# A change to a kernel

A Trainium2 kernel in Tile. Each change is traced through the code before it is run; then its result is given, and at the end why.

## The inputs

From the reference program:

~~~python
D_MODEL = 1024
BATCH = 1
SEQ = 128
DEPTH = 2
DEC_BATCH = 1
DEC_SEQ = 512
PAST_LEN = 128
GRID_W = 64
HEAD_DIM = 64
D_FF = 2816
N_MOD = 9
W_POOL = D_MODEL // 2
W_CONV = D_MODEL - W_POOL
POOL_WINDOWS = (2, 4, 8, 16)
N_POOL_GROUPS = len(POOL_WINDOWS)
POOL_G = W_POOL // N_POOL_GROUPS
CONV_K = 3
W_NAT = D_MODEL // 2
W_DIFF = D_MODEL - W_NAT
H_NAT = W_NAT // HEAD_DIM
H_DIFF = W_DIFF // (2 * HEAD_DIM)
NAT_WIN_R = 8
NAT_WIN_C = 16
ROPE_THETA = 10000.0
Q_BLOCK = 128
N_EVEN = (DEPTH + 1) // 2
N_ODD = DEPTH // 2
EVEN_IN = W_POOL + 3 * W_CONV
ODD_IN = 3 * W_NAT + 3 * W_DIFF
ATTN_SCALE = HEAD_DIM ** -0.5
EPS = 1e-6
kernel_name = 'hybrid_pool_conv_nat_diff_prefix_dit_step'
_first_inputs = setup_inputs
~~~

The reference program's inputs, by name, type and shape:

~~~text
x_prompt: float32 [1, 128, 1024]
x_sample: float32 [1, 512, 1024]
cache_nat_k: float32 [1, 1, 128, 8, 64]
cache_nat_v: float32 [1, 1, 128, 8, 64]
cache_diff_k: float32 [1, 1, 128, 4, 2, 64]
cache_diff_v: float32 [1, 1, 128, 4, 128]
c: float32 [1, 1024]
c_ctx: float32 [1024]
mod_w: float32 [2, 1024, 9216]
mod_b: float32 [2, 9216]
norm_ffn1: float32 [2, 1024]
ffn1_w_in: float32 [2, 1024, 5632]
ffn1_w_out: float32 [2, 2816, 1024]
norm_mix: float32 [2, 1024]
even_w_in: float32 [1, 1024, 2048]
pool_w: float32 [1, 4, 128, 128]
pool_scale: float32 [1, 512]
conv_w: float32 [1, 3, 512]
odd_w_in: float32 [1, 1024, 3072]
nat_rpb: float32 [1, 8, 15, 31]
diff_lambda: float32 [1, 4, 64]
diff_norm: float32 [1, 128]
mix_w_out: float32 [2, 1024, 1024]
norm_ffn2: float32 [2, 1024]
ffn2_w_in: float32 [2, 1024, 5632]
ffn2_w_out: float32 [2, 2816, 1024]
final_norm: float32 [1024]
~~~

## The kernel

This version passes the check below. Parts that the changes do not touch are left out, as marked.

~~~python
import math
from collections import deque
from contextlib import ExitStack, contextmanager
import numpy as np
import concourse.bass as bass
import concourse.tile as tile
from concourse import mybir
F32 = mybir.dt.float32
F32R = mybir.dt.float32r
AF = mybir.ActivationFunctionType
ALU = mybir.AluOpType
AX = mybir.AxisListType
D = 1024
NCTX, NLAT, NT, HT = 128, 512, 640, 320
ROWS, COLS = 8, 64
DFF = 2816
NPAIR = DFF // 128
GROUPS = [4, 4, 4, 5, 5]
MIX_GROUPS = [[3, 5], [2, 2, 4]]
EPS = 1e-6
MAGIC = float(0x5F3759DF)
I32 = mybir.dt.int32
NEG = -1e30
LAM_INIT = 0.8 - 0.6 * math.exp(-0.3 * 1)
HALVES = [(0, HT), (HT, NT)]
# ... lines 26 to 33 stand in the diff
    nc = tc.nc
    pe, act, dve, pool, sp = nc.tensor, nc.scalar, nc.vector, nc.gpsimd, nc.sync
    es = ExitStack()
    with es:
        const = es.enter_context(tc.tile_pool(name="const", bufs=1))
        wpool = es.enter_context(tc.tile_pool(name="wts", bufs=5))
        tmp = es.enter_context(tc.tile_pool(name="tmp", bufs=4))
        psp = es.enter_context(tc.tile_pool(name="ps", bufs=2, space=bass.MemoryType.PSUM))
        x = const.tile([128, 8, NT], F32, name="x")
        h_hi = const.tile([128, 8, NT], F32R, name="h_hi")
        h_lo = const.tile([128, 8, NT], F32R, name="h_lo")
# ... lines 45 to 48 left out
        modt = [const.tile([128, 9, 2, 8], F32, name=f"mod{l}") for l in range(2)]
        sc = const.tile([128, 8, 2], F32, name="sc")
        cond = small[:, 0:16].rearrange("p (k c) -> p k c", c=2)
        norms = small[:, 16:72].rearrange("p (n k) -> p n k", k=8)
        modb = small[:, 72:360].rearrange("p (l m c k) -> p l m c k", l=2, m=9, c=2)
        pscale = small[:, 360:364]
        convw = small[:, 364:376].rearrange("p (j e) -> p j e", j=3)
        @contextmanager
        def later(n):
            tc.cur_priority += n
# ... lines 59 to 65 stand in the diff
        def mmb(shape, name="mmb"):
            return psp.tile(shape, F32, tag="mm", name=name)
        def atb(shape, name="atb"):
            return psp.tile(shape, F32, tag="at", name=name)
        def sb2(name="s2"):
            return psp.tile([128, 1024], F32, tag="s", name=name)
        def t320(name, w=HT):
# ... lines 73 to 79 stand in the diff
            hi = wpool.tile([128, 1024], F32R, tag="whi", name="whi")
            lo = wpool.tile([128, 1024], F32R, tag="wlo", name="wlo")
# ... lines 82 to 94 stand in the diff
            pe.matmul(out, wh, xl, start=False, stop=False)
            pe.matmul(out, wl, xh, start=False, stop=stop)
        def unit_h(out, w, half):
            a, b = HALVES[half]
            for k in range(8):
                mm3(out, w, k, h_hi[:, k, a:b], h_lo[:, k, a:b], k == 0, k == 7)
        def units_k(outs_, half, ks=range(8)):
            a, b = HALVES[half]
            for k in ks:
                for out, w in outs_:
                    mm3(out, w, k, h_hi[:, k, a:b], h_lo[:, k, a:b], k == 0, k == 7)
        sp.dma_start(out=small, in_=A["small"])
        sp.dma_start(out=ident, in_=A["ident"])
        sp.dma_start(out=fold, in_=A["fold"])
# ... lines 109 to 145 stand in the diff
            for c in range(2):
                dve.scalar_tensor_tensor(out=at[:, c, :], in0=modt[l][:, m + 1, c, :], scalar=1.0,
                                         in1=norms[:, 2 * which + l, :], op0=ALU.add, op1=ALU.mult)
            return at, modt[l][:, m]
        acc_t = {}
        def stat(k, half):
            a, b = HALVES[half]
            if k == 0:
                acc_t[half] = [tmp.tile([128, HT], F32, tag="acc", bufs=2, name="acc"), None]
                act.activation(acc_t[half][0], x[:, k, a:b], AF.Square)
                return
            s = t320("sq")
# ... lines 158 to 160 left out
            else:
                acc = acc_t[half][0]
                pool.tensor_tensor(acc, acc, s, ALU.add)
        def rsqrt(y, v, t):
            dve.tensor_scalar(y.bitcast(I32), v.bitcast(I32), -0.5, MAGIC, op0=ALU.mult, op1=ALU.add)
            for _ in range(3):
                dve.tensor_tensor(t, y, y, ALU.mult)
                dve.scalar_tensor_tensor(out=t, in0=t, scalar=-0.5, in1=v, op0=ALU.mult, op1=ALU.mult)
                dve.scalar_tensor_tensor(out=y, in0=t, scalar=1.5, in1=y, op0=ALU.add, op1=ALU.mult)
        SUMT = (0, 128, 192)
        def rinv(ps, terms):
# ... lines 172 to 174 left out
            v, y, t = (tmp.tile([128, 3], F32, tag=n, bufs=2, name=n) for n in ("rv", "ry", "rt"))
            dg = tmp.tile([128, 3, 128], F32, tag="diag", bufs=1, name="dg")
            with tc.high_priority(P_NORM):
                dve.tensor_scalar(v, ps[:, 512:515], 1.0 / D, EPS, op0=ALU.mult, op1=ALU.add)
                rsqrt(y, v, t)
                dve.tensor_tensor(dg, ident.unsqueeze(1).to_broadcast([128, 3, 128]),
                                  y.unsqueeze(2).to_broadcast([128, 3, 128]), ALU.mult)
            for j, (o, n) in enumerate(((0, 128), (128, 128), (256, 64))):
                pe.matmul(ps[:, o:o + n], ones, dg[:, j, 128 - n:128], start=True, stop=True)
            return ps[:, 0:HT]
# ... lines 185 to 191 stand in the diff
            for a, b, c in REGIONS[half]:
                dve.scalar_tensor_tensor(out=t[:, a - a0:b - a0], in0=x[:, k, a:b], scalar=ga[:, c, k:k + 1],
                                         in1=y[:, a - a0:b - a0], op0=ALU.mult, op1=ALU.mult)
            for a, b, c in REGIONS[half]:
                act.activation(h_hi[:, k, a:b], t[:, a - a0:b - a0], AF.Identity, bias=sh[:, c, k:k + 1])
# ... lines 197 to 202 stand in the diff
                dve.scalar_tensor_tensor(out=x[:, k, a:b], in0=ps[:, a - a0:b - a0], scalar=gate[:, c, k:k + 1],
                                         in1=x[:, k, a:b], op0=ALU.mult, op1=ALU.add)
        def out_unit(ws, k, gs, acts, half, gate, bankf):
            a, b = HALVES[half]
            ps = bankf([128, HT])
            for i in range(gs):
                slot = k * gs + i
                mm3(ps, ws[slot // 8], slot % 8, acts[i][0][:, a:b], acts[i][1][:, a:b], i == 0, i == gs - 1)
            add_x(ps, k, half, gate)
        def out_weights(ws, src, k, gs):
            while len(ws) * 8 < (k + 1) * gs:
                with tc.high_priority(P_OUT):
                    ws.append(split_w(load_w(src[len(ws)])))
        def out_group(src, gs, acts, gate, bankf=bank):
            ws = []
            for k in range(8):
                out_weights(ws, src, k, gs)
                for half in range(2):
                    out_unit(ws, k, gs, acts, half, gate, bankf)
        def out_last(src, gs, acts, gate, nxt, bank0=bank):
            ws = []
            for k in range(8):
                out_weights(ws, src, k, gs)
                out_unit(ws, k, gs, acts, 0, gate, bank0)
# ... lines 227 to 229 left out
            for k in range(8):
                out_unit(ws, k, gs, acts, 1, gate, bank)
# ... lines 232 to 235 left out
                if k % 2 == 0 and k and splits:
                    nxt.first.append(splits.pop(0)())
            nxt.chunk(0, 7, y)
            while splits:
                nxt.first.append(splits.pop(0)())
            nxt.y = rinv_half(1)
# ... lines 242 to 248 stand in the diff
                if self.y is not None:
                    for k in range(8):
                        self.chunk(1, k, self.y)
# ... lines 252 to 269 stand in the diff
                for i, t in enumerate(self.xn):
                    dve.tensor_tensor(t, t, self.y.unsqueeze(1).to_broadcast([128, 2, HT]), ALU.mult)
                    sp.dma_start(out=O["yT"][1, 2 * i:2 * i + 2].rearrange("k p n -> p k n"), in_=t)
        def fetcher(units):
            def f():
                raws = [load_w(u) for u in units]
                return [lambda r=r, e=e: split_w(r, e) for r, e in zip(raws, SPLIT_ENG(pool, dve))]
            return f
# ... lines 278 to 308 stand in the diff
                j = 0
# ... lines 310 to 356 stand in the diff
        def lat_cm(t):
            return t.rearrange("p (c r) -> p c r", r=ROWS)
        def lat_rm(t):
            return t.rearrange("p (r c) -> p c r", r=ROWS)
        PADW = NT + 24
# ... lines 362 to 368 stand in the diff
                pw_lo = ep.tile([128, 512], F32R, name="pw_lo", bufs=1)
                act.copy(pw_hi, pw)
                dve.tensor_tensor(pw_lo, pw, pw_hi, ALU.subtract)
                y_t = [(ep.tile([128, NT], F32R, tag="yhi", bufs=8, name="yhi"),
                        ep.tile([128, NT], F32R, tag="ylo", bufs=8, name="ylo")) for _ in range(8)]
                def padded(name):
                    t = ep.tile([128, PADW], F32, tag="pad", bufs=5, name=name)
                    pool.memset(t[:, 0:8], 0.0)
                    pool.memset(t[:, 8 + NCTX:LAT0], 0.0)
                    pool.memset(t[:, LAT0 + NLAT:PADW], 0.0)
                    return t
                def to_padded(f, t, ps, half):
                    lat = lat_rm(t[:, LAT0:LAT0 + NLAT])
                    if half == 0:
                        f(t[:, 8:8 + NCTX], ps[:, 0:NCTX], 0, NCTX)
                        f(lat[:, 0:24, :], lat_cm(ps[:, NCTX:HT]), NCTX, HT)
                    else:
                        f(lat[:, 24:64, :], lat_cm(ps[:, 0:HT]), HT, NT)
                def proj(u, w, tail):
                    for half in range(2):
                        ps = bank([128, HT])
                        unit_h(ps, w, half)
                        tail(ps, half)
                def weight(u):
                    return split_w(load_w(A["even_w"][u]), pool if u % 2 else dve)
                def pool_chain(g, u):
                    half_w = 1 << g
                    inv = ep.tile([128, NT], F32, tag="inv", bufs=1, name="inv")
                    sp.dma_start(out=inv, in_=A["invc"][g:g + 1, :].to_broadcast([128, NT]))
                    s = ep.tile([128, PADW], F32, tag="win", bufs=2, name="win")
                    lo, hi = 1, PADW
                    dve.tensor_tensor(s[:, lo:hi], u[:, lo - 1:hi - 1], u[:, lo:hi], ALU.add)
                    w = 1
                    while w < half_w:
                        s2 = ep.tile([128, PADW], F32, tag="win", bufs=2, name="win")
                        lo, hi = lo + w, hi - w
# ... lines 405 to 452 left out
                def conv_chunk(e, before):
                    hs = ep.tile([128, NT], F32, tag="hs", bufs=1, name="hs")
# ... lines 455 to 461 left out
                    def z_evac(ps, half):
                        def f(o, i, a, b):
                            hv = hs[:, a:b] if a == 0 else lat_cm(hs[:, a:b])
                            dve.tensor_tensor(o, i, hv, ALU.mult)
# ... lines 466 to 469 left out
                    cv = ep.tile([128, NT], F32, tag="d", bufs=2, name="cv")
                    for p0, n, o in ((8, NCTX, 0), (LAT0, NLAT, NCTX)):
                        dve.tensor_scalar(cv[:, o:o + n], z[:, p0 - 1:p0 - 1 + n], convw[:, 0, e:e + 1], None,
                                          op0=ALU.mult)
                        for t in (1, 2):
                            dve.scalar_tensor_tensor(out=cv[:, o:o + n], in0=z[:, p0 - 1 + t:p0 - 1 + t + n],
                                                     scalar=convw[:, t, e:e + 1], in1=cv[:, o:o + n],
                                                     op0=ALU.mult, op1=ALU.add)
                    step()
                    def y_evac(ps, half):
                        a0, b0 = HALVES[half]
                        cl = lat_rm(cv[:, NCTX:NT])
                        y = t320("yb")
                        if half == 0:
                            dve.tensor_tensor(y[:, 0:NCTX], ps[:, 0:NCTX], cv[:, 0:NCTX], ALU.mult)
                            dve.tensor_tensor(lat_cm(y[:, NCTX:HT]), lat_cm(ps[:, NCTX:HT]), cl[:, 0:24, :], ALU.mult)
                        else:
                            dve.tensor_tensor(lat_cm(y), lat_cm(ps), cl[:, 24:64, :], ALU.mult)
                        yh, yl = y_t[4 + e]
                        act.copy(yh[:, a0:b0], y)
                        dve.tensor_tensor(yl[:, a0:b0], y, yh[:, a0:b0], ALU.subtract)
                    ws[6 + 3 * e + 2] = weight(6 + 3 * e + 2) if 6 + 3 * e + 2 < 16 else None
                    proj(6 + 3 * e, ws[6 + 3 * e], y_evac)
                gate = modt[0][:, 5]
                def first(i):
                    pool_mix(i)
                    pool_chain(i + 2, us[i + 2])
                conv_chunk(0, first)
# ... lines 498 to 509 stand in the diff
                    sp.dma_start(out=t, in_=A["cache"][kind])
                    cache[kind] = (t[:, 0:512].rearrange("p (i k) -> p i k", i=4), t[:, 512:1024])
                load_cache(0)
                tab = op_.tile([128, 1280], F32, tag="tab", name="tab", bufs=1)
                mask = tab[:, 0:512]
                sp.dma_start(out=mask, in_=A["mask"])
                bms = [t.rearrange("p (t n) -> p t n", t=2)
                       for t in (tab[:, 512:1280], op_.tile([128, 768], F32, name="bm", bufs=1))]
                for bm in bms:
                    pool.memset(bm[:, :, 256:384], 0.0)
                def lambdas():
                    dn = op_.tile([128, 128], F32, name="dn", bufs=1)
                    sp.dma_start(out=dn, in_=A["dnorm"].to_broadcast([128, 128]))
                    dve.tensor_scalar(dn, dn, 1.0 - LAM_INIT, None, op0=ALU.mult)
                    lp = t320("hn")
                    sp.dma_start(out=lp[:, 0:256], in_=A["lam"].to_broadcast([128, 256]))
                    lv = lp[:, 0:256].rearrange("p (a b d) -> p a b d", a=2, b=2)
                    lam = op_.tile([128, 4], F32, name="lam", bufs=1)
                    lm = t320("hn")
                    lmv = lm[:, 0:128].rearrange("p (a d) -> p a d", a=2)
                    dve.tensor_tensor(lmv, lv[:, :, 0, :], lv[:, :, 1, :], ALU.mult)
                    dve.tensor_reduce(lam[:, 0:2], lmv, axis=AX.X, op=ALU.add)
                    act.activation(lam[:, 0:2], lam[:, 0:2], AF.Exp)
                    dve.tensor_tensor(lam[:, 2:3], lam[:, 1:2], lam[:, 0:1], ALU.subtract)
                    dve.tensor_scalar(lam[:, 3:4], lam[:, 2:3], LAM_INIT, None, op0=ALU.subtract)
                    return dn, lam[:, 3:4]
                def proj_v(which, outn):
                    ws = [split_w(load_w(A["odd_v"][which, r])) for r in range(4)]
                    vt = []
                    for u in range(5):
                        tok = slice(u * 128, (u + 1) * 128)
                        ps = mmb([128, 512])
                        for k in range(8):
                            wh, wl = (t[:, (k % 2) * 512:(k % 2 + 1) * 512] for t in ws[k // 2])
                            xh, xl = h_hi[:, k, tok], h_lo[:, k, tok]
                            pe.matmul(ps, xh, wh, start=(k == 0), stop=False)
# ... lines 546 to 551 left out
                def qk_tiles(i):
                    return (op_.tile([128, NT + 64], F32, tag="qk", bufs=4, name="q"),
                            op_.tile([128, NT], F32, tag="qk", bufs=4, name="k"))
# ... lines 555 to 605 left out
                def y_tiles():
                    return (op_.tile([128, NT], F32R, tag="yhi", bufs=6, name="yhi"),
                            op_.tile([128, NT], F32R, tag="ylo", bufs=6, name="ylo"))
# ... lines 609 to 738 left out
                gate = modt[1][:, 5]
                bias = load_bias(0)
# ... lines 741 to 746 left out
                for i in range(4):
# ... lines 748 to 751 left out
                    if i < 3:
                        bias = load_bias(i + 1)
# ... lines 754 to 756 left out
                    if i < 3:
                        fill_bm(bias, 1)
                    ynat.append(finish(ob, (2, 3, 4, 1), ((NCTX + 64, NT, 0), (NCTX, NCTX + 64, 448))))
                    qk.append(proj_qk(i + 2))
                    if i == 2:
                        out_group(A["mix_w"][1][0:2], 2, ynat[0:2], gate, mmb)
                dv = proj_v(1, "diff_v")
                load_cache(1)
                rope = op_.tile([128, 1280], F32, tag="tab", name="tab", bufs=1)[:, 0:1024]
                rope = rope.rearrange("p (t n) -> p t n", t=2)
                sp.dma_start(out=rope, in_=A["rope"])
                ydif, late = [], None
                for i in range(4):
# ... lines 770 to 772 left out
                    ob = op_.tile([128, 5, 128], F32, tag="ob", bufs=2, name="ob")
                    ss = tmp.tile([128, 5], F32, tag="ss", bufs=2, name="ss")
# ... lines 775 to 780 left out
                    for u in range(5):
                        diff_unit(i, u, q, k, dv, ob, ss)
                        if u == LATE and late is not None:
                            late()
                        if u == LATE3 and i == 3:
                            close(groups=((0, 1, 2),))
                    late = close
                    if i < 2:
                        qk.append(proj_qk(6 + i))
                close(groups=((3, 4),))
# ... lines 791 to 797 stand in the diff
            at0 = tmp.tile([128, 2, 8], F32, tag="modA", bufs=2, name="modA")
            mods0 = (at0, modt[0][:, 0])
# ... lines 800 to 806 stand in the diff
                    o = 512 + 256 * (START_PE.index(q) % 2)
                    for k in range(8):
                        pe.matmul(gps[0:2, o:o + 256], sc[:, k, :], wt[k], start=(k == 0), stop=(k == 7))
                    row = scope[0].tile([2, 256], F32, tag="row", bufs=2, name="row")
                    act.copy(row, gps[0:2, o:o + 256])
# ... lines 812 to 818 stand in the diff
                        for c in range(2):
                            dve.scalar_tensor_tensor(out=acc[:, c, :], in0=wt[k], scalar=sc[:, k, c:c + 1],
                                                     in1=acc[:, c, :], op0=ALU.mult, op1=ALU.add)
                    for m in range(2):
                        for c in range(2):
                            pe.matmul(gv[:, q, m, c:c + 1], acc[:, c, m * 128:(m + 1) * 128], ones[:, 0:1],
                                      start=True, stop=True)
                dve.tensor_tensor(modt[0][:, 0:2, :, q], gv[:, q], modb[:, 0, 0:2, :, q], ALU.add)
                dve.tensor_scalar(at0[:, :, q], modt[0][:, 1, :, q], 1.0, norms[:, 0, q:q + 1],
                                  op0=ALU.add, op1=ALU.mult)
            def load_x(half):
                a, b = HALVES[half]
                sp.dma_start(out=x[:, :, a:b], in_=A["x"][half])
# ... lines 832 to 838 stand in the diff
            load_x(0)
            gemv0(0)
            ys[0] = sums(0)
            load_x(1)
            gemv0(1)
            ys[1] = sums(1)
            splits = n_ffn[0][0].fetch()
            for q in range(8):
                if q + 2 < 8:
                    gemv0(q + 2)
                for half in range(2):
                    h_chunk(half, q, ys[half], mods0)
                if q % 2 and q > 1 or q == 7:
                    n_ffn[0][0].first.append(splits.pop(0)())
            while splits:
                n_ffn[0][0].first.append(splits.pop(0)())
        W = A["w_in"]
# ... lines 856 to 863 stand in the diff
        todo.extend(pieces(1, 3, 4, 5, 6, 7))
        ffn(1, FFN1, n_ffn[1][0], n_odd)
        odd_mixer(n_odd, n_ffn[1][1])
        todo.extend(pieces(1, 8))
        ffn(1, FFN2, n_ffn[1][1], Last(1, FFN2, list))
def zip_l(a, b):
    return list(zip(a, b))
def rope_tables():
    t = np.arange(NLAT)
    row, col = (t % ROWS).astype(np.float64), (t // ROWS).astype(np.float64)
    inv = 1.0 / (10000.0 ** (np.arange(16) / 16))
    out = np.zeros((128, 2, NLAT), np.float32)
    for f in range(128):
        ax, hf, i = (f % 64) // 32, (f % 32) // 16, f % 16
        ang = (row if ax == 0 else col) * inv[i]
# ... lines 879 to 881 left out
def mask_table():
# ... lines 883 to 885 left out
    m = np.stack([np.where(ok, 0.0, NEG).astype(np.float32) for ok in (edge, mid)], axis=1)
    return np.repeat(np.repeat(m, 8, axis=0), 8, axis=2).reshape(128, 512)
def inv_counts():
    out = np.zeros((4, NT), np.float32)
    for g in range(4):
        hw = 1 << g
        for o, n in ((0, NCTX), (NCTX, NLAT)):
            t = np.arange(n)
            cnt = np.clip(t + hw - 1, 0, n - 1) - np.clip(t - hw, 0, n - 1) + 1
            out[g, o:o + n] = (1.0 / cnt).astype(np.float32)
    return out
def layout(I):
    def cols(v):
        return np.moveaxis(v.reshape(v.shape[:-1] + (v.shape[-1] // 128, 128)), -1, 0).reshape(128, -1)
    def units(w, order):
        k, n = w.shape
        u = w.reshape(k // 128, 128, n // 128, 128).transpose(2, 1, 0, 3)
        return u[order].reshape(len(order), 128, -1)
    def outs(w, groups):
        u = w.reshape(w.shape[0] // 128, 128, D // 128, 128)
        parts, k = [], 0
        for g in groups:
            t = u[k:k + g].transpose(2, 0, 1, 3).reshape(g, 8, 128, 128)
            parts.append(t.transpose(0, 2, 1, 3).reshape(g, 128, 1024))
            k += g
        return np.concatenate(parts)
    lat = I["x_sample"][0].reshape(ROWS, COLS, D).transpose(1, 0, 2).reshape(NLAT, D)
    xt = np.concatenate([I["x_prompt"][0], lat], axis=0)
    xt = xt.reshape(2, HT, 8, 128).transpose(0, 3, 2, 1)
    ab = [i + o for i in range(NPAIR) for o in (0, NPAIR)]
# ... lines 916 to 922 left out
    ow = I["odd_w_in"][0]
    small = [np.stack([cols(I["c_ctx"][None])[:, :], cols(I["c"])], axis=2).reshape(128, 16),
             cols(I["norm_ffn1"]), cols(I["norm_mix"]), cols(I["norm_ffn2"]), cols(I["final_norm"][None]),
             np.repeat(cols(I["mod_b"]).reshape(128, 18, 1, 8), 2, axis=2).reshape(128, 288),
             cols(I["pool_scale"]), cols(I["conv_w"][0]), np.zeros((128, 8), np.float32)]
    cnk = I["cache_nat_k"][0, 0].reshape(128, 4, 128).transpose(2, 1, 0).reshape(128, 512)
    cdk = I["cache_diff_k"][0, 0].reshape(128, 4, 128).transpose(2, 1, 0).reshape(128, 512)
    rp = np.zeros((4, 15, 2, 48), np.float32)
    rp[:, :, :, 8:39] = I["nat_rpb"][0].reshape(4, 2, 15, 31).transpose(0, 2, 1, 3)[:, ::-1]
    vw = np.stack([ow[:, 1024:1536], ow[:, 2560:3072]])
    return {
        "small": np.concatenate(small, axis=1),
# ... lines 935 to 941 stand in the diff
        "even_w": units(I["even_w_in"][0], ev),
        "pool_w": I["pool_w"][0].transpose(1, 0, 2).reshape(128, 512),
        "invc": inv_counts(),
        "mix_w": np.stack([outs(I["mix_w_out"][l], MIX_GROUPS[l]) for l in range(2)]),
        "odd_qk": units(ow, qk),
        "odd_v": vw.reshape(2, 4, 2, 128, 512).transpose(0, 1, 3, 2, 4).reshape(2, 4, 128, 1024),
        "cache": np.stack([np.concatenate([cnk, I["cache_nat_v"][0, 0].reshape(128, 512)], axis=1),
                           np.concatenate([cdk, I["cache_diff_v"][0, 0].reshape(128, 512)], axis=1)]),
        "rpb": rp,
        "mask": mask_table(),
        "rope": rope_tables(),
        "dnorm": I["diff_norm"],
        "lam": I["diff_lambda"].reshape(1, 256),
    }
OUTS = {"yT": (2, 8, 128, HT), "kT": (8, 128, 128), "nat_v": (128, 512), "diff_v": (128, 512)}
def kernel(**inputs):
# ... lines 958 to 964 stand in the diff
        body(tc, A, O)
    r = run_bass_kernel_spmd(nc, [arrays], core_ids=[0]).results[0]
    y = r["yT"].transpose(0, 3, 1, 2).reshape(NT, D)
    lat = y[NCTX:].reshape(COLS, ROWS, D).transpose(1, 0, 2).reshape(1, NLAT, D)
    kt = r["kT"].transpose(0, 2, 1)
    nat_k = kt[0:4].transpose(1, 0, 2).reshape(1, 1, NCTX, 8, 64)
    diff_k = kt[4:8].transpose(1, 0, 2).reshape(1, 1, NCTX, 4, 2, 64)
    return (np.ascontiguousarray(y[None, :NCTX]), np.ascontiguousarray(lat), np.ascontiguousarray(nat_k),
            r["nat_v"].reshape(1, 1, NCTX, 8, 64), np.ascontiguousarray(diff_k),
            r["diff_v"].reshape(1, 1, NCTX, 4, 128))
~~~

## The check

Each version is built for the chip and then run in the instruction-level simulator with its race detector on. The run must end, and the outputs must be finite and agree with the reference within bounds. A version can fail by a data race, a semaphore race, a deadlock, NaN or inf, wrong values, a read of memory that it has not written, or a refusal by the build. The simulator fills memory that was never written with NaN and refuses most reads of bytes that still belong to an earlier tile. Tile gives a tile its slot at its first write; tiles of one tag take their slots in the order in which the code first writes them, while other ready work may be reordered; a deadlock over slots is found when the kernel is built.

## Change 1, to the kernel above

~~~diff
--- before.py
+++ after.py
@@ -26,8 +26,8 @@
 REGIONS = [[(0, NCTX, 0), (NCTX, HT, 1)], [(HT, NT, 1)]]
 FFN1, MIX, FFN2 = 0, 1, 2
 SPLIT_ENG = lambda p, d: (p, d, p, d)
-P_GEMV, P_PAIR, P_OUT, P_NORM, P_H = 0, 0, 0, 0, 0
-SECOND = True
+P_OUT, P_NORM = 0, 0
+NPLAIN, GBUFS = 3, 7
 LATE, LATE3 = 1, 3
 START_PE = (0, 2, 3, 5, 6)
 def body(tc, A, O):
@@ -59,7 +59,7 @@
             yield
             tc.cur_priority -= n
         mm_n = [0]
-        scope = [None, {}, 2]
+        scope = [None, {}]
         def bank(shape, name="mm"):
             mm_n[0] += 1
             return psp.tile(shape, F32, tag="mm" if mm_n[0] % 2 else "at", name=name)
@@ -73,7 +73,7 @@
             tag, n, bufs = scope[1][name]
             return scope[0].tile([128, n], F32, tag=tag, bufs=bufs, name=name)[:, 0:min(n, w)]
         def load_w(src):
-            w = wpool.tile([128, 1024], F32, tag="raw", bufs=3, name="raw")
+            w = wpool.tile([128, 1024], F32, tag="raw", bufs=5, name="raw")
             sp.dma_start(out=w, in_=src)
             return w
         def split_w(src, eng=dve):
@@ -82,13 +82,21 @@
             act.copy(hi, src)
             eng.tensor_tensor(lo, src, hi, ALU.subtract)
             return hi, lo
-        def load_mod(src):
-            ks = []
-            for i in range(2):
-                w = scope[0].tile([128, 1024], F32, tag="mraw", bufs=scope[2], name="mraw")
-                sp.dma_start(out=w, in_=src[:, i * 1024:(i + 1) * 1024])
-                ks += [w[:, k * 256:(k + 1) * 256] for k in range(4)]
-            return ks
+        def strassen_w(src_a, src_b):
+            ra, rb = load_w(src_a), load_w(src_b)
+            tt = scope[0].tile([128, 1024], F32, tag="tt", bufs=1, name="tt")
+            dve.tensor_tensor(tt[:, 512:1024], ra[:, 0:512], rb[:, 0:512], ALU.add)
+            x0 = split_w(ra)
+            dve.tensor_tensor(tt[:, 0:512], tt[:, 512:1024], rb[:, 512:1024], ALU.add)
+            dve.tensor_tensor(rb[:, 0:512], rb[:, 0:512], rb[:, 512:1024], ALU.add)
+            dve.tensor_tensor(ra[:, 0:512], tt[:, 0:512], ra[:, 512:1024], ALU.add)
+            x1 = split_w(tt)
+            x2 = split_w(rb)
+            hi = scope[0].tile([128, 512], F32R, tag="whi4", bufs=1, name="whi4")
+            lo = scope[0].tile([128, 512], F32R, tag="wlo4", bufs=1, name="wlo4")
+            act.copy(hi, ra[:, 0:512])
+            dve.tensor_tensor(lo, ra[:, 0:512], hi, ALU.subtract)
+            return [(t[0][:, o:o + 512], t[1][:, o:o + 512]) for t in (x0, x1, x2) for o in (0, 512)] + [(hi, lo)]
         def mm3(out, w, k, xh, xl, start, stop):
             wh, wl = w[0][:, k * 128:(k + 1) * 128], w[1][:, k * 128:(k + 1) * 128]
             pe.matmul(out, wh, xh, start=start, stop=False)
@@ -109,37 +117,41 @@
         dve.memset(ones, 1.0)
         act.activation(sc, cond, AF.Silu)
         parts = {}
-        def gemv(l, m, q):
-            w = load_mod(A["mod_w"][l, m, q])
-            acc = scope[0].tile([128, 2, 256], F32, tag="gacc", bufs=1, name="gacc")
-            for c in range(2):
-                dve.tensor_scalar(acc[:, c, :], w[0], sc[:, 0, c:c + 1], None, op0=ALU.mult)
-            for k in range(1, 8):
+        def gemv(l, m, q, i):
+            w = wpool.tile([128, 1024], F32, tag="raw", bufs=5, name="mraw")
+            sp.dma_start(out=w, in_=A["mod_w"][l, m, q, i])
+            if i == 0:
+                accs[0] = scope[0].tile([128, 2, 512], F32, tag="gacc", bufs=1, name="gacc")
+            acc = accs[0]
+            for j in range(2):
+                k, wk = 2 * i + j, w[:, j * 512:(j + 1) * 512]
                 for c in range(2):
-                    dve.scalar_tensor_tensor(out=acc[:, c, :], in0=w[k], scalar=sc[:, k, c:c + 1],
-                                             in1=acc[:, c, :], op0=ALU.mult, op1=ALU.add)
-            at = scope[0].tile([128, 2, 8, 32], F32, tag="gaccT", bufs=1, name="gaccT")
-            dve.transpose(at.rearrange("p c b i -> p (c b i)"), acc.rearrange("p c f -> p (c f)"))
+                    if k == 0:
+                        dve.tensor_scalar(acc[:, c, :], wk, sc[:, 0, c:c + 1], None, op0=ALU.mult)
+                    else:
+                        dve.scalar_tensor_tensor(out=acc[:, c, :], in0=wk, scalar=sc[:, k, c:c + 1],
+                                                 in1=acc[:, c, :], op0=ALU.mult, op1=ALU.add)
+            if i < 3:
+                return
             if q == 0:
                 parts[l, m] = tmp.tile([128, 2, 32], F32, tag="part", bufs=2, name="part")
             part = parts[l, m]
-            dve.tensor_reduce(part[:, :, 8 * q:8 * q + 8], at, axis=AX.X, op=ALU.add)
-            if q == 3:
+            for c in range(2):
+                at = scope[0].tile([128, 16, 32], F32, tag="gaccT", bufs=1, name="gaccT")
+                dve.transpose(at.rearrange("p b i -> p (b i)"), acc[:, c, :])
+                dve.tensor_reduce(part[:, c, 16 * q:16 * q + 16], at, axis=AX.X, op=ALU.add)
+            if q == 1:
                 ps = sb2("gps")
                 pe.matmul(ps[:, 0:64], fold, part.rearrange("p c b -> p (c b)"), start=True, stop=True)
                 pv = ps[:, 0:64].rearrange("p (c k r) -> p c k r", c=2, r=4)
                 for r in range(4):
                     rows = slice(32 * r, 32 * r + 32)
                     dve.tensor_tensor(modt[l][rows, m], pv[rows, :, :, r], modb[rows, l, m], ALU.add)
+        accs = [None]
         todo = deque()
-        def step():
-            if todo:
-                job = todo.popleft()
-                with later(P_GEMV if job[1] % 3 < 2 else 0):
-                    gemv(*job)
-        def drain():
-            while todo:
-                step()
+        def step(n=2):
+            for _ in range(min(n, len(todo))):
+                gemv(*todo.popleft())
         def derive(l, which):
             m = 3 * which
             at = tmp.tile([128, 2, 8], F32, tag="modA", bufs=2, name="modA")
@@ -185,7 +197,7 @@
         def rinv_half(half):
             acc, last = acc_t.pop(half)
             return rinv(sb2("nps"), [(acc, False), (last, True)])
-        def h_chunk(half, k, y, mods):
+        def h_chunk(half, k, y, mods, whole=None):
             ga, sh = mods
             a0 = HALVES[half][0]
             t = t320("hn")
@@ -197,6 +209,8 @@
             for a, b, c in REGIONS[half]:
                 dve.scalar_tensor_tensor(out=h_lo[:, k, a:b], in0=t[:, a - a0:b - a0], scalar=sh[:, c, k:k + 1],
                                          in1=h_hi[:, k, a:b], op0=ALU.add, op1=ALU.subtract)
+                if whole is not None:
+                    act.activation(whole[:, a:b], t[:, a - a0:b - a0], AF.Identity, bias=sh[:, c, k:k + 1])
         def add_x(ps, k, half, gate):
             a0 = HALVES[half][0]
             for a, b, c in REGIONS[half]:
@@ -242,7 +256,7 @@
         class Next:
             def __init__(self, l, which, fetch):
                 self.l, self.which, self.fetch = l, which, fetch
-                self.first, self.mods, self.y = [], None, None
+                self.first, self.mods, self.y, self.h = [], None, None, [None] * 8
             def scaled(self, k):
                 pass
             def second(self):
@@ -252,18 +266,18 @@
             def chunk(self, half, k, y):
                 if self.mods is None:
                     self.mods = derive(self.l, self.which)
-                h_chunk(half, k, y, self.mods)
+                h_chunk(half, k, y, self.mods, self.h[k])
         class Last(Next):
             def chunk(self, half, k, y):
                 a0, b0 = HALVES[half]
                 if half == 0:
-                    t = scope[0].tile([128, HT], F32, tag="yo", bufs=4, name="yo")
+                    t = t320("hn")
                     dve.scalar_tensor_tensor(out=t, in0=x[:, k, a0:b0], scalar=norms[:, 6, k:k + 1], in1=y,
                                              op0=ALU.mult, op1=ALU.mult)
                     sp.dma_start(out=O["yT"][half, k], in_=t)
             def scaled(self, k):
                 if k == 0:
-                    self.xn = [scope[0].tile([128, NT], F32, tag=("ghi", "glo")[i % 2], bufs=10, name="yn")
+                    self.xn = [scope[0].tile([128, NT], F32, tag=("ghi", "glo")[i % 2], bufs=GBUFS, name="yn")
                                .rearrange("p (k n) -> p k n", k=2) for i in range(4)]
                 act.mul(self.xn[k // 2][:, k % 2, :], x[:, k, HT:NT], norms[:, 6, k:k + 1])
             def second(self):
@@ -278,31 +292,98 @@
         def ffn(l, which, me, nxt, pre=lambda: None):
             f = 2 * l + (which == FFN2)
             w_in, w_out = A["w_in"][f], A["w_out"][f]
-            with tc.tile_pool(name=f"ffn{f}", bufs=10, reuse_waits="tile") as gp:
-                scope[:] = [gp, {n: (n, w, b) for n, w, b in (("hn", HT, 4), ("sq", HT, 3), ("silu", HT, 2), ("g", HT, 2))}, 2]
+            with tc.tile_pool(name=f"ffn{f}", bufs=GBUFS, reuse_waits="tile") as gp:
+                scope[:] = [gp, {n: ("t", HT, 8) for n in ("hn", "sq", "t")}]
+                q_hi = gp.tile([128, 4, 3, HT], F32R, tag="q_hi", bufs=1, name="q_hi")
+                q_lo = gp.tile([128, 4, 3, HT], F32R, tag="q_lo", bufs=1, name="q_lo")
                 pre()
                 g_t = {}
                 def load_pair(j):
-                    with tc.high_priority(P_PAIR):
-                        return [split_w(load_w(w_in[2 * j + i])) for i in range(2)]
+                    return [split_w(load_w(w_in[2 * j + i])) for i in range(2)]
                 def new_g(j):
                     g_t[j] = (gp.tile([128, NT], F32R, tag="ghi", name="ghi"),
                               gp.tile([128, NT], F32R, tag="glo", name="glo"))
-                def pair_tail(j, pa, pb, half):
+                def g_split(j, g, half):
                     a, b = HALVES[half]
-                    s = t320("silu")
-                    act.activation(s, pa, AF.Silu)
-                    g = t320("g")
-                    dve.tensor_tensor(g, s, pb, ALU.mult)
                     ghi, glo = g_t[j]
                     act.copy(ghi[:, a:b], g)
                     dve.tensor_tensor(glo[:, a:b], g, ghi[:, a:b], ALU.subtract)
+                def pair_tail(j, pa, pb, half):
+                    s = t320("t")
+                    act.activation(s, pa, AF.Silu)
+                    dve.tensor_tensor(s, s, pb, ALU.mult)
+                    g_split(j, s, half)
                 def pair_half(j, ws, half):
                     pa = bank([128, HT])
                     unit_h(pa, ws[0], half)
                     pb = bank([128, HT])
                     unit_h(pb, ws[1], half)
                     pair_tail(j, pa, pb, half)
+                def whole_h():
+                    hs = [gp.tile([128, NT], F32, tag=("ghi", "glo")[k % 2], name="hw") for k in range(8)]
+                    me.h = hs
+                    return hs
+                def sums(hs):
+                    for k in range(8):
+                        dve.tensor_tensor(hs[k][:, 0:HT], h_hi[:, k, 0:HT], h_lo[:, k, 0:HT], ALU.add)
+                    for k in range(4):
+                        (a11, a21), (a12, a22) = [(t[:, 0:HT], t[:, HT:NT]) for t in (hs[k], hs[k + 4])]
+                        dve.tensor_tensor(a22, a21, a22, ALU.subtract)
+                        dve.tensor_tensor(a21, a11, a21, ALU.subtract)
+                        dve.tensor_tensor(a11, a22, a11, ALU.subtract)
+                        dve.tensor_tensor(a12, a12, a11, ALU.add)
+                        for d, src in ((slice(0, 2), hs[k + 4].rearrange("p (a n) -> p a n", a=2)),
+                                       (slice(2, 3), a11.unsqueeze(1))):
+                            act.copy(q_hi[:, k, d, :], src)
+                            dve.tensor_tensor(q_lo[:, k, d, :], src, q_hi[:, k, d, :], ALU.subtract)
+                def sums7(hs):
+                    for k in range(4):
+                        act.copy(h_hi[:, k, HT:NT], hs[k][:, HT:NT])
+                        dve.tensor_tensor(h_lo[:, k, HT:NT], hs[k][:, HT:NT], h_hi[:, k, HT:NT], ALU.subtract)
+                def hs_op(k0, half):
+                    a, b = HALVES[half]
+                    return [(h_hi[:, k0 + k, a:b], h_lo[:, k0 + k, a:b]) for k in range(4)]
+                def q_op(n):
+                    return [(q_hi[:, k, n, :], q_lo[:, k, n, :]) for k in range(4)]
+                def strassen_pair(j):
+                    b11, b21, t2, t1, t3, b22, t4 = strassen_w(w_in[2 * j], w_in[2 * j + 1])
+                    new_g(j)
+                    def prod(out, w, xs, start, stop):
+                        for k in range(4):
+                            mm3(out, w, k, xs[k][0], xs[k][1], start and k == 0, stop and k == 3)
+                    a, b = mmb([128, HT], "pa"), atb([128, HT], "pb")
+                    prod(a, b11, hs_op(0, 0), True, False)
+                    c11 = t320("t")
+                    act.copy(c11, a)
+                    prod(b, b21, hs_op(4, 0), True, True)
+                    dve.tensor_tensor(c11, b, c11, ALU.add)
+                    act.activation(c11, c11, AF.Silu)
+                    prod(a, t2, q_op(2), False, False)
+                    c12 = t320("t")
+                    act.copy(c12, a)
+                    ec = sb2("pe")
+                    e, c = ec[:, 0:HT], ec[:, 512:512 + HT]
+                    prod(e, t1, q_op(1), True, False)
+                    c22 = t320("t")
+                    act.copy(c22, e)
+                    prod(a, t3, hs_op(0, 1), False, True)
+                    c21 = t320("t")
+                    act.copy(c21, a)
+                    dve.tensor_tensor(c22, c22, a, ALU.subtract)
+                    prod(e, b22, q_op(0), False, True)
+                    dve.tensor_tensor(c12, e, c12, ALU.subtract)
+                    dve.tensor_tensor(c11, c11, c12, ALU.mult)
+                    g_split(j, c11, 0)
+                    prod(c, t4, hs_op(4, 1), True, True)
+                    dve.tensor_tensor(c21, c, c21, ALU.add)
+                    act.activation(c21, c21, AF.Silu)
+                    dve.tensor_tensor(c21, c21, c22, ALU.mult)
+                    g_split(j, c21, 1)
+                def make_gate():
+                    gate = tmp.tile([128, 2, 8], F32, tag="gate", bufs=2, name="gate")
+                    for c in range(2):
+                        dve.tensor_scalar(gate[:, c, :], modt[l][:, 3 * which + 2, c, :], 0.5, None, op0=ALU.mult)
+                    return gate
                 gate = None
                 bounds = [sum(GROUPS[:i]) for i in range(len(GROUPS) + 1)]
                 pend = None
@@ -310,47 +391,46 @@
                 while j < NPAIR:
                     if j == 0:
                         w0, w1 = me.first[0:2], me.first[2:4]
+                        hs = whole_h()
                         new_g(0)
                         new_g(1)
                         for half in range(2):
                             if half:
-                                if not SECOND:
-                                    me.second()
                                 p = [t[:, o:o + HT] for t in (sb2("m2"), sb2("m2")) for o in (0, 512)]
-                            else:
-                                p = [bank([128, HT]) for _ in range(4)]
-                            if half:
                                 units_k(zip_l(p[0:2], w0), half)
                                 unit_h(p[2], w1[0], half)
                             else:
+                                p = [bank([128, HT]) for _ in range(4)]
                                 units_k(zip_l(p[0:3], (w0[0], w0[1], w1[0])), half)
-                            if SECOND and not half:
-                                with tc.high_priority(P_H):
-                                    me.second()
+                                me.second()
                             pair_tail(0, p[0], p[1], half)
                             unit_h(p[3], w1[1], half)
                             pair_tail(1, p[2], p[3], half)
-                        step()
                         j = 2
-                    else:
+                    elif j < NPLAIN:
                         w = load_pair(j)
                         new_g(j)
                         pair_half(j, w, 0)
                         pair_half(j, w, 1)
                         j += 1
-                    step()
+                    else:
+                        strassen_pair(j)
+                        j += 1
+                    if j == 2:
+                        sums(hs)
+                    if j == NPLAIN:
+                        sums7(hs)
+                    if j >= NPLAIN:
+                        step(max(3, -(-len(todo) // (NPAIR - j + 1))))
                     if pend is not None:
-                        out_group(*pend)
+                        if gate is None:
+                            gate = make_gate()
+                        out_group(*pend, gate)
                         pend = None
                     if j in bounds[1:-1]:
                         g = bounds.index(j) - 1
-                        if gate is None:
-                            gate = tmp.tile([128, 2, 8], F32, tag="gate", bufs=2, name="gate")
-                            for c in range(2):
-                                dve.tensor_scalar(gate[:, c, :], modt[l][:, 3 * which + 2, c, :], 0.5, None,
-                                                  op0=ALU.mult)
-                        pend = (w_out[bounds[g]:bounds[g + 1]], GROUPS[g], [g_t[i] for i in range(bounds[g], bounds[g + 1])], gate)
-                drain()
+                        pend = (w_out[bounds[g]:bounds[g + 1]], GROUPS[g], [g_t[i] for i in range(bounds[g], bounds[g + 1])])
+                step(len(todo))
                 out_last(w_out[bounds[-2]:NPAIR], GROUPS[-1], [g_t[i] for i in range(bounds[-2], NPAIR)], gate, nxt)
                 if isinstance(nxt, Last):
                     nxt.second()
@@ -362,7 +442,7 @@
         LAT0 = NCTX + 16
         def even_mixer(me, nxt):
             with tc.tile_pool(name="even", bufs=2, reuse_waits="tile") as ep:
-                scope[:] = [ep, dict(hn=("win", PADW, 2), sq=("d", NT, 2), yb=("inv", NT, 1)), 1]
+                scope[:] = [ep, dict(hn=("win", PADW, 2), sq=("d", NT, 2), yb=("inv", NT, 1))]
                 pw = ep.tile([128, 512], F32, tag="pad", bufs=5, name="pw")
                 sp.dma_start(out=pw, in_=A["pool_w"])
                 pw_hi = ep.tile([128, 512], F32R, name="pw_hi", bufs=1)
@@ -498,12 +578,12 @@
                 conv_chunk(1, lambda i: pool_mix(i + 2))
                 conv_chunk(2, lambda i: None)
                 conv_chunk(3, lambda i: None)
-                drain()
+                step(len(todo))
                 out_group(A["mix_w"][0][0:3], 3, y_t[0:3], gate)
                 out_last(A["mix_w"][0][3:8], 5, y_t[3:8], gate, nxt)
         def odd_mixer(me, nxt):
             with tc.tile_pool(name="odd", bufs=2, reuse_waits="tile") as op_:
-                scope[:] = [op_, dict(hn=("p", NT, 4), sq=("p", NT, 4)), 1]
+                scope[:] = [op_, dict(hn=("p", NT, 4), sq=("p", NT, 4))]
                 cache = {}
                 def load_cache(kind):
                     t = op_.tile([128, 1024], F32, tag="cache", bufs=1, name="cache")
@@ -791,7 +871,7 @@
                 out_group(A["mix_w"][1][2:4], 2, ynat[2:4], gate, mmb)
                 out_last(A["mix_w"][1][4:8], 4, ydif, gate, nxt, mmb)
         def pieces(l, *ms):
-            return [(l, m, q) for m in ms for q in range(4)]
+            return [(l, m, q, i) for m in ms for q in range(2) for i in range(4)]
         def start():
             gps = sb2("gps")
             gv = gps[:, 0:32].rearrange("p (k m c) -> p k m c", m=2, c=2)
@@ -800,7 +880,7 @@
             def gemv0(q):
                 wt = []
                 for i in range(4):
-                    w = scope[0].tile([128, NT], F32, tag=("ghi", "glo")[i % 2], bufs=10, name="m0")
+                    w = scope[0].tile([128, NT], F32, tag=("ghi", "glo")[i % 2], bufs=GBUFS, name="m0")
                     sp.dma_start(out=w[:, 0:512], in_=A["mod_w0"][q][:, i * 512:(i + 1) * 512])
                     wt += [w[:, 0:256], w[:, 256:512]]
                 if q in START_PE:
@@ -812,7 +892,7 @@
                     for m in range(2):
                         pe.transpose(gv[:, q, m, :], row[:, m * 128:(m + 1) * 128], ident[0:2, 0:2])
                 else:
-                    acc = scope[0].tile([128, 2, 256], F32, tag="gacc", bufs=1, name="gacc")
+                    acc = scope[0].tile([128, 2, 512], F32, tag="gacc", bufs=1, name="gacc")[:, :, 0:256]
                     for c in range(2):
                         dve.tensor_scalar(acc[:, c, :], wt[0], sc[:, 0, c:c + 1], None, op0=ALU.mult)
                     for k in range(1, 8):
@@ -832,7 +912,7 @@
             def sums(half):
                 for k in range(8):
                     stat(k, half)
-                y = scope[0].tile([128, HT], F32, tag="ysb", bufs=2, name="ysb")
+                y = t320("t")
                 act.copy(y, rinv_half(half))
                 return y
             ys = [None, None]
@@ -856,8 +936,9 @@
         n_ffn = [[Next(l, w, fetcher([W[2 * l + (w == FFN2)][u] for u in range(4)])) for w in (FFN1, FFN2)] for l in range(2)]
         n_even = Next(0, MIX, fetcher([A["even_w"][u] for u in range(4)]))
         n_odd = Next(1, MIX, fetcher([A["odd_qk"][u] for u in range(4)]))
-        todo.extend(pieces(0, 2, 3, 4, 5, 6, 7))
+        todo.extend(pieces(0, 2, 3, 4, 5, 6))
         ffn(0, FFN1, n_ffn[0][0], n_even, start)
+        todo.extend(pieces(0, 7))
         even_mixer(n_even, n_ffn[0][1])
         todo.extend(pieces(0, 8) + pieces(1, 0, 1, 2))
         ffn(0, FFN2, n_ffn[0][1], n_ffn[1][0])
@@ -935,7 +1016,7 @@
         "x": xt,
         "ident": np.eye(128, dtype=np.float32),
         "fold": np.tile(np.eye(32, dtype=np.float32), (4, 4)),
-        "mod_w": I["mod_w"].reshape(2, 8, 128, 9, 4, 256).transpose(0, 3, 4, 2, 1, 5).reshape(2, 9, 4, 128, 2048),
+        "mod_w": I["mod_w"].reshape(2, 4, 2, 128, 9, 2, 512).transpose(0, 4, 5, 1, 3, 2, 6).reshape(2, 9, 2, 4, 128, 1024),
         "mod_w0": I["mod_w"][0].reshape(8, 128, 9, 8, 128)[:, :, 0:2].transpose(3, 1, 0, 2, 4).reshape(8, 128, 2048),
         "w_in": np.stack([units(I[n][l], ab) for l in range(2) for n in ("ffn1_w_in", "ffn2_w_in")]),
         "w_out": np.stack([outs(I[n][l], GROUPS) for l in range(2) for n in ("ffn1_w_out", "ffn2_w_out")]),
@@ -958,7 +1039,7 @@
     import concourse.bacc as bacc
     from concourse.bass_utils import run_bass_kernel_spmd
     arrays = {n: np.ascontiguousarray(a) for n, a in layout({n: np.asarray(a) for n, a in inputs.items()}).items()}
-    nc = bacc.Bacc("TRN2", target_bir_lowering=False, num_devices=1)
+    nc = bacc.Bacc("TRN2", target_bir_lowering=False, num_devices=1, dynamic_dma_scratch_size=1024)
     A = {n: nc.dram_tensor(n, a.shape, F32, kind="ExternalInput").ap() for n, a in arrays.items()}
     O = {n: nc.dram_tensor(n, s, F32, kind="ExternalOutput").ap() for n, s in OUTS.items()}
     with tile.TileContext(nc, schedule_with_timeline_sim=True) as tc:
~~~

### Trace

Step 1. Diff hunks, in order.
- Constants: `P_*` shortened, `NPLAIN, GBUFS = 3, 7`. `scope` loses its third entry.
- `load_w`: "raw" goes from 3 to 5 slots. `strassen_w` is new (tags "tt", "whi4", "wlo4", bufs 1).
- `gemv` is cut into four i-pieces per q, drawing on "raw", "gacc", "gaccT" and "part". `step(n)` replaces `step`/`drain`.
- `h_chunk` takes `whole` and may write `whole[:, a:b]`. `Next` gets `self.h = [None] * 8`, and `chunk` passes `self.h[k]`.
- `Last` uses `t320("hn")` and 7 ghi/glo slots.
- `ffn`: one tag "t" with 8 slots, `q_hi`/`q_lo`, `whole_h`, `sums`, `sums7`, `strassen_pair`, and a new loop.
- Mixer scopes; `pieces`; the `start` tags; `todo` order; `mod_w` layout; `dynamic_dma_scratch_size=1024`.

Step 2. Does the ffn pool fit? It is added up in bytes per partition.
- ffn pool: ghi and glo 14 × 2560 = 35840; q_hi and q_lo 30720; t 10240; tt 4096; whi4 and wlo4 4096; gacc 4096; gaccT 2048; row 2 × 1024 = 2048. Sum 93184.
- wts: raw, whi, wlo at 5 × 4096 each, 61440.
- const: x, h_hi and h_lo 61440, plus modulation, small, ident, fold, ones and sc, about 4288 if the unseen tiles have the shapes their uses imply.
- tmp: about 5120 in the printed lines (acc 2560, diag 1536, part 512, small ones).
- Total about 225472. The Trainium skill gives 224 KiB active, 229376, and describes the DMA-descriptor scratch as a carveout; the diff sets that to 1024, leaving 228352. The sum fits by under 3 KiB, with some const and tmp lines left out, so this closes only as likely.

Step 3. Can ghi/glo with 7 slots deadlock? `gemv0` writes 2 tiles of each tag per q and reads them only in that q, so 2 are enough. In the FFN loop the eight hw tiles take 4 per tag, g0 and g1 make 6, and g2 makes 7. `sums7` at `j == NPLAIN` is written before `strassen_pair(3)` writes g3, and the last hw readers are in `sums`/`sums7`. After that g3 and g4 reuse hw slots, and `out_group` frees g0 to g3. At the end the last group has 5 tiles and the pending group is consumed before it. No cycle appears.

Step 4. Is the Strassen algebra right? After `sums`, with original blocks a11, a12, a21, a22: the new a22 is a21−a22, the new a21 is a11−a21, the new a11 is (a21−a22)−a11, and the new a12 is a12 plus that. The weights give t1 = b11+b12, t2 = t1+b22, t3 = b12+b22, t4 = t2+b21. This is the Winograd form with A12, A22, B12 and B21 negated; the signs come back in `e - c12`, `c22 - a` and `c + c21`. In `strassen_w`, `split_w(ra)` precedes the overwrite of `ra[:, 0:512]`, and that overwrite precedes none of x0's reads. No fault is found.

Step 5. Are the PSUM groups in `strassen_pair` sound? Bank a: `prod(a, b11, ..., True, False)`, then t2 and t3 without start. The skill allows a synchronised mid-group read, and Tile orders same-bank accesses of two engines. `e` and `c` are in `ec` at 0 and 512 floats, different banks, so the start on `c` cannot clear `e`'s bits. Closed.

Step 6. Operands: each `dve.tensor_tensor` in `strassen_pair` has at most one PSUM input (`b, c11`; `c22, a`; `e, c12`; `c, c21`), as the skill requires. The pool engine gets no PSUM operand from the new code.

Step 7. Who writes the hw tiles before `sums` reads them? `whole_h` makes eight [128, 640] tiles and sets `me.h = hs`. `sums` writes columns 0:320 with `dve.tensor_tensor(hs[k][:, 0:HT], h_hi..., h_lo...)`. Columns 320:640 are written only by `h_chunk`'s `act.activation(whole[:, a:b], ...)`, reached through `chunk(1, k, self.y)` in `second`, under `if self.y is not None`.
For f = 1, 2, 3, `out_last` sets `nxt.y = rinv_half(1)`, and `me.second()` runs after `whole_h`, with `self.h[k]` set. In those cases both halves are written.

Step 8. The same question for f = 0, `ffn(0, FFN1, n_ffn[0][0], n_even, start)`. `pre()` runs `start` before `whole_h`. `start` calls `h_chunk(half, q, ys[half], mods0)` for both halves with four arguments, so `whole` is None and only `h_hi`/`h_lo` are written. Does `start` set `n_ffn[0][0].y`? Its lines are all printed, in the kernel or the diff: it appends to `.first` and touches neither `.y` nor `.h`. No `out_last` names n_ffn[0][0] as `nxt` either. `self.y` therefore stays None, and `second` does nothing, since its loop stands under the `if` and the next line is `def chunk`.

Step 9. Running `sums(hs)` at j = 2, f = 0: hs[0] to hs[7] get columns 0:320. At k = 0, `(a11, a21), (a12, a22)` are the halves of hs[0] and hs[4], and the first operation is `dve.tensor_tensor(a22, a21, a22, ALU.subtract)`. It reads hs[0][:, 320:640] and hs[4][:, 320:640], which nothing has written under these tiles. The ghi/glo slots held the "m0" tiles of `gemv0`, whose DMAs filled columns 0:512. So columns 320:512 may still belong to an earlier tile, and 512:640 were not written by those DMAs. Every schedule meets this, since no instruction writing those columns exists.

Step 10. Remaining places. `gemv` pieces: `pieces` orders q then i, so `accs[0]` is made at i = 0 and used through i = 3; the layout reshape (2,4,2,128,9,2,512) transposed to (l, m, q, i, p, j, n) matches `w[:, j * 512:...]`. `todo` for (0,7) now lands in the even mixer; its `step` calls there are partly left out, and `step(len(todo))` empties the queue before `out_group`. `ys` in tag "t" takes 2 of 8 slots, leaving six for hn and sq. None of these competes.

Step 11. Weighing. The one certain fault is the first FFN's read of the right halves of the hw tiles before any write. Space is tight but appears to fit, and no slot cycle was found. The unwritten read comes before any resulting NaN could reach an output. The forecast is a refused read of unwritten or stale tile bytes in `sums` of the first FFN.

Verdict before the run: it reads memory that it has not written, or goes out of bounds (chance of passing: 3 in 100).

### Result

The version read memory that it had not written, or went out of bounds.

~~~text
RuntimeError: Attempt to read data for sbuf tensor hw_506 (id: 113) accessed memory that's potentially conflicting with
  - m0_364 (line 883, 
~~~

## Trying a fix

Steps 8 and 9 found it: the message's hw_506 is one of the tiles from `whole_h`, and m0_364 the earlier `gemv0` tile. The text is cut after line 883. The repair must fill columns 320:640 when `me.y` is None; `sums` already adds `h_hi` and `h_lo`.

~~~diff
--- before.py
+++ after.py
@@ -326,5 +326,6 @@
                 def sums(hs):
                     for k in range(8):
-                        dve.tensor_tensor(hs[k][:, 0:HT], h_hi[:, k, 0:HT], h_lo[:, k, 0:HT], ALU.add)
+                        n = NT if me.y is None else HT
+                        dve.tensor_tensor(hs[k][:, 0:n], h_hi[:, k, 0:n], h_lo[:, k, 0:n], ALU.add)
                     for k in range(4):
                         (a11, a21), (a12, a22) = [(t[:, 0:HT], t[:, HT:NT]) for t in (hs[k], hs[k + 4])]
~~~

For the first FFN, `start` has written both halves of `h_hi` and `h_lo`, so one add per tile covers all 640 columns before the subtractions. The other FFNs keep their ScalarE writes and the 320-column add. No tile or slot is added: each of ghi and glo still peaks at 7. The main risk is a fault that the refused read hid, such as a Strassen sign; the algebra and bank use appear sound. Chance of passing: 85 in 100.

The patched version stopped with an error in the simulator.

~~~text
RuntimeError: Attempt to read from psum tensor pa_954 but that data is in the middle of an accumulation group. 
~~~

### A second try, on top of the first

The first fault is gone: hw_506 is no longer named, and a fault it hid now shows. The message, shown as one sentence, refuses a read of pa_954 in the middle of an accumulation group. In `strassen_pair`, pa is `a`: `prod(a, b11, hs_op(0, 0), True, False)` leaves the group open, and `act.copy(c11, a)` reads it. Step 5 called this closed, which overlooked the check. The same slip recurs: `act.copy(c12, a)` follows t2 with stop False, and `act.copy(c22, e)` follows t1. The repair here closes each group before its read and keeps the sums. Setting only the stop flags would leave later matmuls without start adding to a closed group; instead every product gets its own group, and VectorE adds the running sums in c12, c21 and c22.

~~~diff
--- before.py
+++ after.py
@@ -354,24 +354,25 @@
                             mm3(out, w, k, xs[k][0], xs[k][1], start and k == 0, stop and k == 3)
                     a, b = mmb([128, HT], "pa"), atb([128, HT], "pb")
-                    prod(a, b11, hs_op(0, 0), True, False)
-                    c11 = t320("t")
-                    act.copy(c11, a)
-                    prod(b, b21, hs_op(4, 0), True, True)
-                    dve.tensor_tensor(c11, b, c11, ALU.add)
-                    act.activation(c11, c11, AF.Silu)
-                    prod(a, t2, q_op(2), False, False)
+                    prod(a, b11, hs_op(0, 0), True, True)
                     c12 = t320("t")
                     act.copy(c12, a)
+                    prod(b, b21, hs_op(4, 0), True, True)
+                    c11 = t320("t")
+                    dve.tensor_tensor(c11, b, c12, ALU.add)
+                    act.activation(c11, c11, AF.Silu)
+                    prod(a, t2, q_op(2), True, True)
+                    dve.tensor_tensor(c12, a, c12, ALU.add)
                     ec = sb2("pe")
                     e, c = ec[:, 0:HT], ec[:, 512:512 + HT]
-                    prod(e, t1, q_op(1), True, False)
+                    prod(e, t1, q_op(1), True, True)
                     c22 = t320("t")
                     act.copy(c22, e)
-                    prod(a, t3, hs_op(0, 1), False, True)
+                    prod(a, t3, hs_op(0, 1), True, True)
                     c21 = t320("t")
-                    act.copy(c21, a)
-                    dve.tensor_tensor(c22, c22, a, ALU.subtract)
-                    prod(e, b22, q_op(0), False, True)
-                    dve.tensor_tensor(c12, e, c12, ALU.subtract)
+                    dve.tensor_tensor(c21, a, c12, ALU.add)
+                    dve.tensor_tensor(c12, c22, c12, ALU.subtract)
+                    dve.tensor_tensor(c22, c22, c21, ALU.subtract)
+                    prod(e, b22, q_op(0), True, True)
+                    dve.tensor_tensor(c12, e, c12, ALU.add)
                     dve.tensor_tensor(c11, c11, c12, ALU.mult)
                     g_split(j, c11, 0)
~~~

All seven products now end their groups before any read, and each restart of `a` or `e` waits for its readers. The sums match: c12 becomes e plus t1 minus the first two products, c21 holds the three, c22 is t1 minus c21. Four "t" tiles stay, one PSUM input per instruction, no new slots. The risk is a further hidden fault, mainly wrong values from the Strassen signs or a left-out line. Chance of passing: 85 in 100.

The patched version passed the check.

The passing run confirms that both refused reads are gone and the outputs agree; the patched version was not run on a chip. The cure gives up accumulation across products in PSUM: the pair now has three more VectorE operations and two fewer ScalarE copies, while all seven products remain. "one PSUM input per instruction" should read at most one: `dve.tensor_tensor(c12, c22, c12, ALU.subtract)` and `dve.tensor_tensor(c22, c22, c21, ALU.subtract)` have none. No run tried the stop flags alone. The printed code shows no further place to mend.

## Why change 1 failed

The first deciding rule is the stated check: most reads of bytes that still belong to an earlier tile are refused. Before the change there were no "hw" tiles. The FFN read only `h_hi` and `h_lo`, and `start` fills both halves of those.

By the code, a chip would be harmed by this fault: leftover bytes would enter `q_hi`/`q_lo` and, through `sums7`, the right half of chunks 0 to 3 of `h_hi`/`h_lo`, so pairs from 3 on would be wrong (not run).

The second rule comes from the simulator's own refusal: PSUM data may not be read while its accumulation group is open. The old pairs kept to it, since `unit_h` sets stop at `k == 7` before `pair_tail` reads the bank. `strassen_pair` read `a` and `e` between products of one group. The Trainium skill's PSUM page says that the hardware allows a synchronised read of a partial sum there, and that the stop flag has no observable effect, so this second fault is one of the check and not shown to harm a chip. The second try therefore only meets the check's rule; the fault that would harm a chip is cured by the first try.

The trace in hindsight. Steps 7 to 9 decided the first result and hold.

Step 5 was wrong for this check. It rested on what the hardware allows and wrote "Closed", but the simulator refuses a read in an open group. The first run could not show this, because it stopped in `sums`, before any `strassen_pair`; the run of the first try did. Step 11's "one certain fault" was therefore one of two.

The sums of step 2 recount to 93184, 225472 and 228352. Step 2 rested partly on left-out const and tmp tiles, and step 10 on left-out calls of `step`. The patched version, with the same tiles, was built and passed, which settles the doubts of steps 2, 3 and 10.

Step 4's signs are borne out by the pass as well: the patched version forms the same sums from the same seven products, only partly on VectorE instead of in PSUM.

To carry over. When a new tile is filled half by one helper and half by an optional path such as `whole` under `self.y is not None`, run the first caller by hand, whose producer may be a separate start-up routine. Check that every column read has a writer there. For each PSUM read, also check that the last matmul before it closed its group: what the hardware allows is not always what the check accepts.
